# A change to a kernel

A Trainium2 kernel in raw Bass. Each change is traced through the code before it is run; then its result is given, and at the end why.

## The inputs

From the reference program:

~~~python
D_MODEL = 1024
BATCH = 1
SEQ = 512
DEPTH = 1
D_CONV = 1024
CONV_K = 31
D_RNN = 1280
LRU_HEADS = 16
LRU_BLOCK = D_RNN // LRU_HEADS
LRU_CONV_K = 4
LRU_C = 8.0
D_FF = ((int(math.ceil(8 * D_MODEL / 3)) + 255) // 256) * 256
IN_SPLITS = (2 * D_CONV, D_RNN, D_RNN, D_MODEL, D_MODEL)
D_IN = sum(IN_SPLITS)
EPS = 1e-6
D_FF_2 = 2816
N_MOD = 9
GLA_HEADS = 4
GLA_DK = D_MODEL // 2
GLA_DV = D_MODEL
GLA_HK = GLA_DK // GLA_HEADS
GLA_HV = GLA_DV // GLA_HEADS
GLA_RANK = 16
GLA_TAU = 16.0
GLA_CHUNK = 64
FOX_HEADS = 16
FOX_HD = D_MODEL // FOX_HEADS
FOX_W = FOX_HEADS * FOX_HD
Q_BLOCK = 128
SPLITS = (GLA_DK, GLA_DK, GLA_DV, GLA_RANK, GLA_DV, FOX_W, FOX_W, FOX_W, FOX_HEADS, D_MODEL, D_MODEL)
IN_COLS = 2 * GLA_DK + 2 * GLA_DV + GLA_RANK + 3 * FOX_W + FOX_HEADS + 2 * D_MODEL
_drawn_inputs = setup_inputs
def setup_inputs(seed=0):
    out = dict(first_inputs(seed))
    for name, value in second_inputs(seed + 1).items():
        if name != "x":
            out[name + "_2"] = value
    return out
def setup_inputs(seed=0):
    import zlib
    import numpy as np
    out = dict(_drawn_inputs(seed))
    spreads = {}
    factors = {'norm1_g': 4.742,
     'b_in': 2.683,
     'conv_dw_b': 10.443,
     'conv_ln_g': 28.54,
     'conv_ln_b': 29.64,
     'conv_b_out': 20.989,
     'lru_conv_b': 3.307,
     'lru_ba': 29.467,
     'lru_bx': 25.29,
     'norm2_g': 11.569,
     'norm_f_g': 2.668,
     'g_post_2': 3.064,
     'b_a_2': 4.912,
     'b_f_2': 52.408,
     'g_gla_2': 64.879,
     'w_pb_2': 4.3}
    for name, (base, spread) in spreads.items():
        noise = np.random.default_rng([zlib.crc32(name.encode()), seed]).standard_normal(out[name].shape)
        drawn = base * np.exp(spread * noise) if base else spread * noise
        out[name] = __import__('jax').numpy.asarray(drawn.astype(out[name].dtype))
    for name, factor in factors.items():
        out[name] = (out[name] * factor).astype(out[name].dtype)
    return out
~~~

## The kernel

This version passes the check below. Parts that the changes do not touch are left out, as marked.

~~~python
from contextlib import ExitStack
import concourse.bass as bass
from concourse import mybir
F32 = mybir.dt.float32
F32R = mybir.dt.float32r
I32 = mybir.dt.int32
U8 = mybir.dt.uint8
ACT = mybir.ActivationFunctionType
ALU = mybir.AluOpType
AX_X = mybir.AxisListType.X
ds = bass.ds
P = 128
T = 512
D = 1024
KD = D // P
D_RNN = 1280
KR = D_RNN // P
HEADS_LRU, LRU_BLOCK = 16, 80
TAPS, LTAPS = 31, 4
FF = 2816
FA, FB = 12, 10
PAD, LPAD = TAPS - 1, LTAPS - 1
EPS = 1e-6
GLA_HEADS, GLA_V = 4, 256
FOX_HEADS, FOX_HD = 16, 64
# ... lines 26 to 28 left out
RING, SRING, AHEAD = 8, 4, 3
ADA_SLOTS = 4
SOME = 4 * P
# ... lines 32 to 53 left out
LIES = [("win", 0, 72, 0), ("gates0", 0, 10, 104), ("ga", 0, 16, 72), ("gates1", 0, 10, 122), ("gb", 0, 16, 88),
# ... lines 55 to 57 left out
NCOLS = 0
for _n, _c in [("norm1_g", 8), ("b_in", 52), ("conv_dw_w", TAPS * 8), ("conv_dw_b", 8), ("conv_ln_g", 8),
               ("conv_ln_b", 8), ("conv_b_out", 8), ("lru_conv_w", LTAPS * 10), ("lru_conv_b", 10),
               ("lru_ba", 10), ("lru_bx", 10), ("lru_lambda", 10), ("norm2_g", 8), ("norm_f_g", 8),
               ("c_2", 8), ("b_ada_2", 72), ("g_pre_2", 24), ("g_post_2", 24), ("b_a_2", 4), ("g_gla_2", 8),
               ("b_f_2", 1)]:
    COLS[_n] = (NCOLS, _c)
    NCOLS += _c
# ... lines 66 to 72 stand in the diff
NORM = {n: i for i, n in enumerate(["n1", "ln", "n2", "nf", "post1", "post2", "post3"])}
GLA_FIRST, GLA_EXP_FIRST = ["bc", "kc", "d1"], ["eb", "ef1", "es1"]
GLA_IN = []
for _l in range(1, 8):
    GLA_IN += [f"k{_l}", f"q{_l}"] + (["d2"] if _l == 1 else []) + ([f"d{_l + 2}"] if _l < 6 else ["do"] if _l == 6 else [])
GLA_IN += [f"x{_n}" for _n in range(6)] + ["kd", "y"]
# ... lines 79 to 81 left out
GLA_EXP += ["eo", "ao"] + [f"sq{_n}" for _n in range(4)] + [f"on{_n}" for _n in range(4)]
GLA_MM = [f"m{_l}" for _l in range(8)] + ["o0", "o1", "pv0", "pv1"]
GLA_CP = ["ms"] + [f"c{_l}" for _l in range(8)] + ["ao"]
def build(nc, stream, ada, xT, cols_d, consts_d, masks_d, wa2_d, out, spill_ga, spill_gb, spill_rv):
    ctx = ExitStack()
    with ctx:
        def sb(name, shape, dt=F32):
            return ctx.enter_context(nc.sbuf_tensor(name, shape, dt))
        def sem(name):
            return ctx.enter_context(nc.semaphore(name))
        raw = sb("raw", [P, RING, SOME])
        whi = sb("whi", [P, SRING, SOME], F32R)
        wlo = sb("wlo", [P, SRING, SOME], F32R)
        a_hi = sb("a_hi", [P, KD, T], F32R)
        a_lo = sb("a_lo", [P, KD, T], F32R)
        b_hi = sb("b_hi", [P, FA, T], F32R)
        b_lo = sb("b_lo", [P, FA, T], F32R)
        U_ST, X_ST = PAD + T, LPAD + T
# ... lines 100 to 103 left out
        G = sb("G", [P, G_END])
        sq = sb("sq", [P, 2, T])
        tmp = sb("tmp", [P, 2, T])
        cols = sb("cols", [P, NCOLS])
        consts = sb("consts", [P, 2, P])
        ones = sb("ones", [P, P])
# ... lines 110 to 116 left out
        a5 = sb("a5", [P, T])
        ident = consts[:, 0, :]
        tri = consts[:, 1, :]
        def col(name, k):
            at, n = COLS[name]
            return cols[:, at + k:at + k + 1] if isinstance(k, int) else cols[:, ds(k + at, 1)]
        def tiles(at, n):
            return G[:, at:at + n * T].rearrange("p (n t) -> p n t", t=T)
        X = tiles(X0, KD)
        U = G[:, 0:XR0].rearrange("p (n t) -> p n t", t=U_ST)
        XR = G[:, XR0:X0].rearrange("p (n t) -> p n t", t=X_ST)
        RG = tiles(X0, KR)
        R5 = tiles(S0, 5)
# ... lines 130 to 134 left out
        ADA_SUM = G[:, KD * T + 2 * D:KD * T + 3 * D]
# ... lines 136 to 139 left out
        VA = G[:, 12 * T:20 * T].rearrange("p (n t) -> p n t", t=D)
        B0 = X0 + KD * T
        BC, KC, EE, EB, KQ, AD = (G[:, B0 + i * T:B0 + (i + 1) * T] for i in range(6))
# ... lines 143 to 153 left out
        PR, PT = tiles(B0, 2), tiles(B0 + 2 * T, 2)
# ... lines 155 to 164 left out
        SQ_FIRST = tiles(S0, KD)
# ... lines 166 to 168 left out
        bank = [ctx.enter_context(nc.psum_tensor(f"bank{i}", [P, T], F32)) for i in range(6)]
# ... lines 170 to 172 left out
        AUX, BCAST = bank[4], bank[5]
        A5 = [G[:, S0 + j * T:S0 + (j + 1) * T] for j in (6, 7, 8)] + [XR[:, KR, LPAD:X_ST], a5[:, :]]
        IG = [AUX[:, :], BCAST[:, :], G[:, S0 + 5 * T:S0 + 6 * T], sq[:, 0, :], sq[:, 1, :]]
        SQUARED, SCANNED = bank[6][:, :], bank[7][:, :]
        def conv_banks(m):
            return (AUX[:, :], BCAST[:, :]) if m in (1, 3) else (bank[6][:, :], bank[7][:, :])
# ... lines 179 to 183 left out
        evac = [sem(f"evac{i}") for i in range(4)]
        a_val, a_hi_w, opa = sem("a_val"), sem("a_hi_w"), sem("opa")
        b_val, b_hi_w, opb = sem("b_val"), sem("b_hi_w"), sem("opb")
        ld_x = [sem(f"ld_x_{i}") for i in range(4)]
        ld_c, ld_m, ld_w2, ld_ga, ld_x2 = (sem(f"ld_{n}") for n in ("c", "m", "w2", "ga", "x2"))
        ld_g2, ld_b2 = ([sem(f"ld_{n}2_{i}") for i in range(2)] for n in "gb")
        vchain = sem("vchain")
        achain = sem("achain")
        const_ready = sem("const_ready")
# ... lines 193 to 198 stand in the diff
        st_ready = sem("st_ready")
        bc_ready = sem("bc_ready")
        x_ready = sem("x_ready")
        stage_out = [sem("stage_out0"), sem("stage_out1")]
        conv_done = sem("conv_done")
        centred = sem("centred")
# ... lines 205 to 235 left out
            def next(self, ins):
                self.n += 1
                ins.then_inc(self.s, 1)
                self.eng.wait_ge(self.s, self.n if self.i is None else self.i * self.per + self.n)
# ... lines 240 to 251 left out
        def wait_used(eng, name, i, s):
            eng.wait_ge(used, i * per_turn(name)[0] + (PLAN[name][0] + s + 1 + SRING))
# ... lines 254 to 260 left out
        def wait_evac(eng, name, i, j):
            t = tile_no(name, j)
            eng.wait_ge(evac[t % 4], i * per_turn(name)[1] + (t // 4 + 2))
        def bank_of(name, j):
            return bank[tile_no(name, j) % 4]
# ... lines 266 to 269 left out
        def _(sp):
            def load(base, i, s, at=0):
# ... lines 272 to 274 left out
                sp.dma_start(raw[:, p % RING, :], src).then_inc(raw_landed[p % RING], 16)
# ... lines 276 to 283 left out
            def ada_run(gu, mod0, turns):
                base = PLAN[gu][0] + 8
                with sp.Fori(0, turns) as i:
                    for s in range(8):
                        load(base, i, s)
                        if s == 0 and mod0 == 0:
                            sp.wait_ge(used, PLAN["mix"][0] + 2 + SRING)
# ... lines 291 to 308 left out
        def _(pool):
# ... lines 310 to 321 left out
            def add_up(norm, k):
                pool.wait_ge(sq_ready, 8 * norm + k + 1)
                if k == 1:
                    pool.tensor_tensor(SQ_ACC, sq[:, 0, :], sq[:, 1, :], ALU.add).then_inc(sq_summed, 2)
                else:
                    pool.wait_ge(sq_summed, 8 * norm + k)
                    pool.tensor_tensor(SQ_ACC, SQ_ACC, sq[:, k % 2, :], ALU.add).then_inc(sq_summed, 1)
# ... lines 329 to 353 left out
        def _(act):
            own = Steps(act, achain)
            def split(name, i, s):
                p = PLAN[name][0] + s
                if isinstance(i, int) and p + 8 * i >= NPANELS:
                    return
                n = per_turn(name)[0]
                act.wait_ge(raw_landed[p % RING], i * (16 * n // RING) + (p // RING + 1) * 16)
                act.wait_ge(used, i * n + (p + 1))
                act.activation(whi[:, p % SRING, :], raw[:, p % RING, :], ACT.Copy).then_inc(hi_done, 1)
            def tick(name, i, s, n=2):
                for x in range(s, s + n):
                    split(name, i, x + AHEAD)
            def square(norm, k, value):
                if 8 * norm + k - 1 > 0:
                    act.wait_ge(sq_summed, 8 * norm + k - 1)
                act.activation(sq[:, k % 2, :], value, ACT.Square).then_inc(sq_ready, 1)
            def first_square(k, value):
                act.activation(SQ_FIRST[:, k, :], value, ACT.Square).then_inc(sq_ready, 1)
# ... lines 373 to 377 left out
            def round_a(fill, val, shift=None, name=None):
                for k in range(KD):
                    if k in (0, 5, 6, 7):
                        tick(name, 0, max(k - 4, 0), 1)
                    act.wait_ge(a_val, val + k + 1)
                    if shift is None:
                        act.activation(a_hi[:, k, :], tmp[:, k % 2, :], ACT.Copy).then_inc(a_hi_w, 1)
                    else:
                        act.activation(a_hi[:, k, :], tmp[:, k % 2, :], ACT.Identity, bias=shift(k)).then_inc(a_hi_w, 1)
# ... lines 387 to 389 left out
            def wide_tick(name, i, j, begun=0):
                tick(name, i, *((begun, 5 - begun) if j == 0 else (4 + j, 1)))
# ... lines 392 to 396 left out
            def gates_turn(name, i, begun=0):
                for pr in range(2):
                    wide_tick(name, i, 2 * pr, begun)
                    wait_used(act, name, i, 4 + 2 * pr)
                    wait_evac(act, name, i, 2 * pr + 1 - 4)
                    act.activation(SIL[:, pr, :], bank_of(name, 2 * pr)[:, :], ACT.Silu)\
                       .then_inc(evac_of(name, 2 * pr), 1)
                    wide_tick(name, i, 2 * pr + 1)
                    wait_evac(act, name, i, 2 * pr + 1)
                    act.activation(b_hi[:, ds(i * 2 + pr, 1), :].rearrange("p a t -> p (a t)"), tmp[:, pr, :],
                                   ACT.Copy).then_inc(b_hi_w, 1)
            def ffn_down(name, K, norm, copy):
                for m in range(KD):
                    packed_tick(name, m, K)
                    if copy:
                        wait_used(act, name, 0, ((m + 1) * K - 1) // 4)
                        act.activation(Y[:, m, :], bank_of(name, m)[:, :], ACT.Copy).then_inc(evac_of(name, m), 1)
                    if norm is not None:
                        wait_evac(act, name, 0, m)
                        square(norm, m, (X if norm in (NORM["n2"], NORM["nf"]) else Y)[:, m, :])
                    if norm == NORM["post1"]:
                        weighted_square(0, m)
            def ffn(n, norm):
                ffn_gates(f"gu{n}a", FA // 2, 4)
# ... lines 421 to 443 stand in the diff
                    act.wait_ge(conv_done, m if m == 5 else m - 1)
                even, odd = conv_banks(m)
# ... lines 446 to 456 stand in the diff
                    act.activation(R5[:, pr, :], bank[2 * pr + 1][:, :], ACT.Sigmoid,
                                   bias=col("b_in", 4 * i + 2 * pr + 1)).then_inc(evac[2 * pr + 1], 1)
            for t in range(16, 16 + 2 * KR):
                m = (t - 16) % KR
                wide_tick("win", t // 4, t % 4)
                wait_used(act, "win", t // 4, 4 + t % 4)
                act.activation(XR[:, m + 1, LPAD:X_ST] if t < 16 + KR else RG[:, m, :], bank[t % 4][:, :],
                               ACT.Identity if t < 16 + KR else ACT.Gelu_apprx_tanh, bias=col("b_in", t))\
                   .then_inc(evac[t % 4], 1)
                if t in (19, 29):
                    begin_taps(4 if t == 19 else 5)
            def lru_gates(half):
                name = f"gates{half}"
                for o in range(10):
                    m, w = o // 2, o % 2
                    n = 5 * half + m
                    tick(name, 0, o, 1)
                    wait_used(act, name, 0, o)
                    if o == 1 and not half:
                        act.wait_ge(opb, FILL_B["xb"] + KR)
# ... lines 477 to 480 left out
                    act.activation(IG[m] if w else R5[:, m, :], bank_of(name, o)[:, :], ACT.Sigmoid,
                                   bias=col("lru_bx" if w else "lru_ba", n)).then_inc(evac_of(name, o), 1)
            def lru_decay(half, some):
                for m in some:
                    n = 5 * half + m
                    wait_evac(act, f"gates{half}", 0, 2 * m)
                    act.activation(A5[m], R5[:, m, :], ACT.Exp, scale=lru_c[:, 0, n:n + 1]).then_inc(achain, 1)
                    own.n += 1
                    act.wait_ge(achain, own.n)
                    act.activation(R5[:, m, :], R5[:, m, :], ACT.Tanh, scale=lru_c[:, 1, n:n + 1]).then_inc(decay, 1)
            def lru_root(half):
                for m in range(5):
                    act.wait_ge(var_ready, 5 * half + m + 1)
                    act.activation(R5[:, m, :], R5[:, m, :], ACT.Sqrt).then_inc(root, 1)
# ... lines 495 to 511 left out
            wait_evac(act, "win", 0, 12)
            wait_evac(act, "win", 0, 14)
# ... lines 514 to 549 left out
            for s in range(k_panels(KR, KD)):
                tick("lruo", 0, s, 1)
                if s == 1:
                    for j in range(2):
                        act.wait_ge(stage_out[j], 16 * KD // 2)
                    act.wait_ge(opb, FILL_B["yb"] + KR)
                    act.dma_start(GA[:, :, :], spill_ga).then_inc(ld_ga, 16)
                    act.dma_start(X[:, :, :], xT).then_inc(ld_x2, 16)
# ... lines 558 to 579 left out
            for t in range(8):
                wide_tick("qka", t // 4, t % 4, 4 if t == 0 else 0)
                wait_used(act, "qka", t // 4, 4 + t % 4)
                act.activation(QK[:, t % 4 * 2 + t // 4, :], bank_of("qka", t)[:, :], ACT.Copy,
                               scale=float(P) ** -0.5 if t < 4 else 1.0).then_inc(evac_of("qka", t), 1)
# ... lines 585 to 629 left out
            with act.Fori(0, GLA_HEADS) as i:
# ... lines 631 to 643 left out
                for label in GLA_EXP:
# ... lines 645 to 661 left out
                    else:
# ... lines 663 to 666 left out
                        else:
                            wait_in("y")
                            ins = act.activation(ONH[:, ds(i, 1), arg, :].rearrange("p a e -> p (a e)"), out_ps, ACT.Copy,
                                                 scale=small[:, 6, arg:arg + 1])
# ... lines 671 to 687 left out
            def keep_qk(j):
                wait_used(act, "qkb", 0, 2 * j + 1)
                to = (KH if j % 2 else QH)[j // 2 % 2]
                for e in range(2):
                    ins = act.activation(to[ROWS[e], e, :], bank_of("qkb", j)[ROWS[e], :], ACT.Copy,
                                         scale=1.0 if j % 2 else FOX_HD ** -0.5)
                ins.then_inc(evac_of("qkb", j), 1)
            def fox_exp(u):
# ... lines 696 to 698 left out
                act.activation(PR[:, u % 2, 0:n], bank[6 + u % 2][:, 0:n], ACT.Exp,
                               bias=small[:, 6, u % 4:u % 4 + 1], accum_out=small[:, 5, u % 4:u % 4 + 1])\
# ... lines 701 to 778 left out
        def _(pe):
            def panel(name, i, s, ks, out_ps, ops, first, last, q0=0, done=True, ready=None):
                p = PLAN[name][0] + s
                pe.wait_ge(lo_done, i * per_turn(name)[0] + (p + 1 + RING))
                hi, lo = ops
                for q, k in enumerate(ks):
                    if ready:
                        pe.wait_ge(ready[0], ready[1] + k + 1)
                    c = slice((q0 + q) * P, (q0 + q + 1) * P)
                    w_hi, w_lo = whi[:, p % SRING, c], wlo[:, p % SRING, c]
                    pe.matmul(out_ps, w_hi, hi[:, k, :], start=first and q == 0, stop=False)
                    pe.matmul(out_ps, w_lo, hi[:, k, :], start=False, stop=False)
                    mm = pe.matmul(out_ps, w_hi, lo[:, k, :], start=False, stop=last and q == len(ks) - 1)
                if done:
                    mm.then_inc(used, 1)
            def bank_free(name, i, j):
                t = tile_no(name, j)
                pe.wait_ge(evac[t % 4], i * per_turn(name)[1] + (t // 4 + 1))
            OPA, OPB = (a_hi, a_lo), (b_hi, b_lo)
            def tile8(name, i, j, ops, ready, fill, wait_ops):
                bank_free(name, i, j)
                for h in range(2):
                    if wait_ops:
                        pe.wait_ge(ready, fill + 4 * h + 4)
# ... lines 803 to 807 left out
            def wide_turn(name, i, ops, ready, fill, halves=(0, 1), beside=None):
                for h in halves:
                    for j in range(4):
                        if h == 0:
                            bank_free(name, i, j)
                        panel(name, i, 4 * h + j, range(4 * h, 4 * h + 4), bank_of(name, j)[:, :], ops, h == 0, h == 1,
                              ready=(ready, fill) if j == 0 else None)
                        if beside:
                            beside(4 * h + j)
            def first_turn(name, ops, ready, fill, beside=None):
                for k in range(2):
                    for j in range(4):
                        if k == 0:
                            bank_free(name, 0, j)
                        panel(name, 0, j, (k,), bank_of(name, j)[:, :], ops, k == 0, False, q0=k, done=False,
                              ready=(ready, fill) if j == 0 else None)
                for j in range(4):
                    panel(name, 0, j, (2, 3), bank_of(name, j)[:, :], ops, False, False, q0=2,
                          ready=(ready, fill) if j == 0 else None)
                wide_turn(name, 0, ops, ready, fill, (1,))
            def wide_stage(name, ops, ready, fill, turns, later=0):
                if not later:
                    first_turn(name, ops, ready, fill)
                with pe.Fori(max(later, 1), turns) as i:
                    wide_turn(name, i, ops, ready, fill)
            def tile_packed(name, m, K, ops, ready, fill, beside=None):
                bank_free(name, 0, m)
                k = 0
                while k < K:
                    f = m * K + k
                    n = min(4 - f % 4, K - k)
                    if m == 0:
                        pe.wait_ge(ready, fill + k + n)
                    panel(name, 0, f // 4, range(k, k + n), bank_of(name, m)[:, :], ops, k == 0, k + n == K,
                          q0=f % 4, done=(f + n) % 4 == 0)
# ... lines 843 to 845 left out
            def sum_tile(k, value, done):
                for tt in range(4):
                    mm = pe.matmul(AUX[:, tt:tt + 1], value[:, tt * P:(tt + 1) * P], ones[:, 0:1],
                                   start=(k == 0 and tt == 0), stop=(k == KD - 1 and tt == 3), skip_group_check=True)
                if done is not None:
                    mm.then_inc(done, 1)
            def sum_up(norm):
                pe.wait_ge(sq_summed, 8 * norm + KD - 1)
                sum_tile(0, SQ_ACC, None)
                sum_square(norm, KD - 1)
            def sum_square(norm, k):
                pe.wait_ge(sq_ready, 8 * norm + k + 1)
                sum_tile(k, sq[:, k % 2, :], sq_summed)
            def sum_at(sums, at, value, first=False):
                for tt in range(4):
                    mm = pe.matmul(sums[:, at + tt:at + tt + 1], value[:, tt * P:(tt + 1) * P], ones[:, 0:1],
                                   start=first and tt == 0, stop=tt == 3, skip_group_check=True)
                return mm
            def sums_between(b, norm):
                pe.wait_ge(sq_summed, 8 * norm + KD - 1)
                sum_at(AUX, 0, SQ_ACC, True)
                pe.wait_ge(cross_ready, 3 * b + 2)
                sum_at(bank[6], 0, BA, True)
                sum_at(bank[6], 4, CA)
                pe.wait_ge(sq_ready, 8 * norm + KD)
                sum_at(AUX, 0, sq[:, (KD - 1) % 2, :]).then_inc(sq_summed, 1)
                pe.wait_ge(cross_ready, 3 * b + 3)
                sum_at(bank[6], 4, CROSS[:, (KD - 1) % 2, :])
                pe.wait_ge(gsq_ready, KD * (b + 1))
                sum_at(bank[6], 0, GSQ[:, (KD - 1) % 2, :]).then_inc(between, 1)
            def two_roots(n):
                keep_warm(12)
                broadcast(n, src=ROOT1)
# ... lines 879 to 891 stand in the diff
                    mm = pe.matmul(AUX[:, 2 * tt:2 * tt + 2], sq[:, k % 2, tt * P:(tt + 1) * P], one_g2[:, k, :],
                                   start=(k == 0 and tt == 0), stop=(k == KD - 1 and tt == 3), skip_group_check=True)
                mm.then_inc(sq_summed, 1)
            def keep_warm(n):
                for _ in range(n):
                    pe.matmul(bank[7][:, 0:P], ones[:, :], ones[:, :], start=True, stop=True)
            def broadcast(n, src=small[:, 1, 0:4], dst=BCAST, warm=0):
                keep_warm(warm)
                pe.wait_ge(st_ready, n)
                for j in range(4):
                    mm = pe.matmul(dst[:, j * P:(j + 1) * P], src[:, j:j + 1].to_broadcast([P, P]), ident,
                                   start=j == 0, stop=j == 3, skip_group_check=True)
                mm.then_inc(bc_ready, 1)
            def ffn(n, norm, ada_mods, fill):
                for half, K in (("a", FA), ("b", FB)):
# ... lines 907 to 909 left out
                    if with_ada:
                        m0 = 0 if half == "a" else 6
                        def ada_sum(turns_done):
                            pe.wait_ge(ada_used, turns_done * 8 + (8 * m0 + ADA_SLOTS))
                            for j in range(8):
                                mm = pe.matmul(AUX[:, 8 + j:9 + j], ADA_SUM[:, j * P:(j + 1) * P], ones[:, 0:1],
                                               start=(j == 0), stop=(j == 7), skip_group_check=True)
                            mm.then_inc(ada_psum, 1)
# ... lines 918 to 921 left out
                        with pe.Fori(1, with_ada) as i:
                            wide_turn(name, i, OPA, opa, fill, beside=lambda n: ada_sum(i) if n == 2 else None)
                        ada_sum(with_ada)
                    if turns > with_ada:
                        first = 0 if half == "a" and not with_ada else 1
                        if not first:
                            first_turn(name, OPA, opa, fill)
                        with pe.Fori(max(with_ada, 1 - first), turns) as i:
                            wide_turn(name, i, OPA, opa, fill)
                    name = f"dn{n}{half}"
                    for m in range(KD):
                        tile_packed(name, m, K, OPB, opb, FILL_B[f"ffn{n}{half}"])
                        if n == 1 and half == "b" and m:
                            sum_both(m - 1)
                if n == 1:
                    sum_both(KD - 1)
                elif n == 2:
                    sums_between(0, norm)
                else:
# ... lines 941 to 950 stand in the diff
                    m = o // 2
                    ks = [k for k in (m - 1, m, m + 1) if 0 <= k < 5]
                    bank_free(name, 0, o)
                    pe.wait_ge(opb, FILL_B["xb"] + 5 * half + ks[-1] + 1)
                    panel(name, 0, o, [5 * half + k for k in ks], bank_of(name, o)[:, :], OPB, True, True,
                          q0=ks[0] - m + 1)
            lru_gates(0)
            for i in range(2):
                wide_turn("ga", i, OPA, opa, FILL_A["h1"])
            lru_gates(1)
            for i in range(2):
                wide_turn("gb", i, OPA, opa, FILL_A["h1"])
            def statistics(p):
# ... lines 964 to 968 left out
                if p == 4:
                    pe.wait_ge(ix_done, KR)
# ... lines 971 to 981 left out
                tile8("mix", 0, m, OPB, opb, FILL_B["mix"], m == 0)
# ... lines 983 to 991 left out
            def row_panel(name, i, k, ops):
# ... lines 993 to 995 left out
                for j in range(4):
# ... lines 997 to 1003 left out
                    mm = pe.matmul(out_ps, lo[:, k, c], w_hi, start=False, stop=k == KD - 1)
                mm.then_inc(used, 1)
# ... lines 1006 to 1018 left out
            with pe.Fori(0, GLA_HEADS) as i:
# ... lines 1020 to 1034 left out
                for c in range(4):
                    cc = slice(c * P, (c + 1) * P)
                    mm = pe.matmul(bank[6][:, cc], KC[:, cc], q_h[:, cc], start=True, stop=True)
                mm.then_inc(gla_mm, 1)
                for l in range(1, 8):
# ... lines 1040 to 1042 left out
                    for c in range(4):
                        cc = slice(c * P, (c + 1) * P)
                        mm = pe.matmul(bank[6 + l % 2][:, cc], KQ[:, cc], KQ[:, cc], start=True, stop=True)
                    mm.then_inc(gla_mm, 1)
# ... lines 1047 to 1061 left out
                for t in range(4):
                    out_ps = bank[4 + t // 2][:, t % 2 * GLA_V:(t % 2 + 1) * GLA_V]
                    for j in range(t + 1):
                        a = AD[:, t * P:(t + 1) * P] if j == t else AO[:, place[j, t] * P:(place[j, t] + 1) * P]
                        mm = pe.matmul(out_ps, a, VA[:, j, ds(i * GLA_V, GLA_V)], start=j == 0, stop=j == t)
# ... lines 1067 to 1079 left out
            def qk_half(q):
# ... lines 1081 to 1083 left out
                panel("qkb", 0, q // 2, (k, k + 1), bank_of("qkb", j)[:, :], OPA, k == 0, k == 6, q0=k % 4,
                      done=q % 2 == 1)
# ... lines 1086 to 1095 left out
            for m in range(KD):
# ... lines 1097 to 1100 left out
                for t in range(4):
                    mm = pe.transpose(bank[4 + m % 2][:, t * P:(t + 1) * P],
# ... lines 1103 to 1110 left out
            def turned(u):
# ... lines 1112 to 1115 left out
                for j in range(u // 2 % 4 + 1):
                    c = slice(j * P, (j + 1) * P)
                    mm = pe.transpose(bank[4 + u % 2][:, c], PR[:, u % 2, c], ident)
                mm.then_inc(fox_t, 1)
            for s in range(STEPS):
# ... lines 1121 to 1136 left out
                for j in range(t + 1):
                    for e in range(2):
                        mm = pe.matmul(bank_of("heads", p)[e * FOX_HD:(e + 1) * FOX_HD, t * P:(t + 1) * P],
# ... lines 1140 to 1150 left out
        def _(dve):
            own = Steps(dve, vchain)
            stat = [0]
            filled = {"a": 0, "b": 0}
# ... lines 1155 to 1180 left out
            def lo_a(fill, k, shift=None):
                dve.wait_ge(a_hi_w, FILL_A[fill] + k + 1)
                if shift is None:
                    ins = dve.tensor_tensor(a_lo[:, k, :], tmp[:, k % 2, :], a_hi[:, k, :].bitcast(F32), ALU.subtract)
                else:
                    ins = dve.scalar_tensor_tensor(out=a_lo[:, k, :], in0=tmp[:, k % 2, :], scalar=shift(k),
                                                   in1=a_hi[:, k, :].bitcast(F32), op0=ALU.add, op1=ALU.subtract)
                ins.then_inc(opa, 1)
            def operand_a(fill, scale, shift=None):
                for k in range(KD + 1):
                    if k < KD:
                        if k > 1:
                            dve.wait_ge(opa, FILL_A[fill] + k - 1)
                        dve.scalar_tensor_tensor(out=tmp[:, k % 2, :], in0=X[:, k, :], scalar=scale(k), in1=BCAST[:, :],
                                                 op0=ALU.mult, op1=ALU.mult).then_inc(a_val, 1)
                    if k:
                        lo_a(fill, k - 1, shift)
                filled["a"] = FILL_A[fill] + KD
# ... lines 1199 to 1209 left out
            def gate_pair(name, i, pr, at):
                wait_evac(dve, name, i, 2 * pr)
                wait_used(dve, name, i, 5 + 2 * pr)
                dve.wait_ge(opb, i * 2 + (at + pr - 1))
                dve.tensor_tensor(tmp[:, pr, :], SIL[:, pr, :], bank_of(name, 2 * pr + 1)[:, :], ALU.mult)\
                   .then_inc(evac_of(name, 2 * pr + 1), 1)
                dve.wait_ge(b_hi_w, i * 2 + (at + pr + 1))
                dve.tensor_tensor(b_lo[:, ds(i * 2 + pr, 1), :].rearrange("p a t -> p (a t)"), tmp[:, pr, :],
                                  b_hi[:, ds(i * 2 + pr, 1), :].rearrange("p a t -> p (a t)").bitcast(F32),
                                  ALU.subtract).then_inc(opb, 1)
# ... lines 1220 to 1250 left out
            def ffn(n, with_ada):
                for half, K in (("a", FA), ("b", FB)):
# ... lines 1253 to 1285 left out
                    for m in range(KD):
                        if n > 1 and half == "a":
                            break
                        acc = X if n == 1 else Y
# ... lines 1290 to 1292 left out
                        dve.tensor_tensor(acc[:, m, :], acc[:, m, :], bank_of(name, m)[:, :], ALU.add)\
# ... lines 1294 to 1296 left out
            dve.memset(ones[:, :], 1.0).then_inc(vchain, 1)
            own.n += 1
            dve.wait_ge(vchain, 1)
            for s, n in ((lo_done, RING), (used, SRING), (ada_used, ADA_SLOTS)):
                dve.memset(small[:, 4, 0:1], 0.0).then_inc(s, n)
                dve.wait_ge(s, n)
            assert PLAN["qkb"][1] % 4 == 0
            for s in evac:
# ... lines 1305 to 1316 stand in the diff
            dve.wait_ge(ld_m, 16)
# ... lines 1318 to 1325 stand in the diff
            own.next(dve.tensor_scalar(w2, e, 2.0, None, ALU.add))
            own.next(dve.reciprocal(acc, w2))
            own.next(dve.tensor_tensor(w, e, acc, ALU.mult))
            own.next(dve.tensor_tensor(w2, w, w, ALU.mult))
            own.next(dve.tensor_scalar(acc, w2, 1.0 / 17, 1.0 / 15, ALU.mult, ALU.add))
            for n in (13, 11, 9, 7, 5, 3, 1):
                own.next(dve.tensor_tensor(acc, acc, w2, ALU.mult))
                own.next(dve.tensor_scalar(acc, acc, 1.0 / n, None, ALU.add))
            own.next(dve.scalar_tensor_tensor(out=acc, in0=acc, scalar=2.0, in1=w, op0=ALU.mult, op1=ALU.mult))
            lam = cols[:, COLS["lru_lambda"][0]:COLS["lru_lambda"][0] + KR]
            own.next(dve.tensor_scalar(w, lam, -1.0, 0.0, ALU.mult, ALU.max))
            own.next(dve.tensor_tensor(w, w, acc, ALU.add))
            own.next(dve.tensor_scalar(lru_c[:, 0, :], w, -8.0, None, ALU.mult))
            own.next(dve.tensor_scalar(lru_c[:, 1, :], w, 8.0, None, ALU.mult))
            def conv_taps(m, lo, hi):
                dst = U[:, m, PAD:U_ST]
                even, odd = conv_banks(m)
                for k in range(lo, hi):
# ... lines 1344 to 1347 left out
                    src, wk = U[:, m + 1, k:k + T], col("conv_dw_w", 8 * k + m)
                    acc = odd if k % 2 else even
                    if k == 0:
                        ins = dve.tensor_scalar(acc, src, wk, col("conv_dw_b", m), ALU.mult, ALU.add)
                    elif k == 1:
                        ins = dve.tensor_scalar(acc, src, wk, None, ALU.mult)
                    else:
                        ins = dve.scalar_tensor_tensor(out=tmp[:, 0, :] if k == TAPS - 2 else acc, in0=src, scalar=wk,
                                                       in1=acc, op0=ALU.mult, op1=ALU.add)
                    own.behind(ins)
                    if k == TAPS - 1:
                        own.all()
                        dve.tensor_tensor(dst, even, tmp[:, 0, :], ALU.add).then_inc(conv_done, 1)
                        dve.wait_ge(conv_done, m + 1)
            def conv_run(lo, hi):
                for m in range(lo // TAPS, -(-hi // TAPS)):
# ... lines 1364 to 1374 stand in the diff
            def lru_conv(m):
                wait_evac(dve, "win", 0, 16 + m)
                dst, acc = XR[:, m, LPAD:X_ST], bank[4 + m % 2][:, :]
                for k in range(LTAPS):
                    src = XR[:, m + 1, k:k + T]
                    if k == 0:
                        ins = dve.tensor_scalar(acc, src, col("lru_conv_w", m), col("lru_conv_b", m), ALU.mult, ALU.add)
                    else:
                        ins = dve.scalar_tensor_tensor(out=dst if k == LTAPS - 1 else acc, in0=src,
                                                       scalar=col("lru_conv_w", KR * k + m), in1=acc,
# ... lines 1385 to 1391 stand in the diff
                    n = 5 * half + m
                    wait_evac(dve, f"gates{half}", 0, 2 * m + 1)
                    dve.tensor_tensor(XR[:, n, LPAD:X_ST], XR[:, n, LPAD:X_ST], IG[m], ALU.mult).then_inc(ix_done, 1)
            def lru_variance(half):
                for m in range(5):
                    dve.wait_ge(decay, 5 * half + m + 1)
# ... lines 1398 to 1400 left out
                    dve.scalar_tensor_tensor(out=R5[:, m, :], in0=SQUARED, scalar=1.0, in1=R5[:, m, :],
                                             op0=ALU.add, op1=ALU.mult).then_inc(var_ready, 1)
                dve.wait_ge(var_ready, 5 * half + 5)
            def lru_scan(half):
                for m in range(5):
                    n = 5 * half + m
                    xr = XR[:, n, LPAD:X_ST]
                    dve.wait_ge(root, n + 1)
                    dve.wait_ge(ix_done, n + 1)
                    own.next(dve.tensor_tensor(SQUARED, xr, R5[:, m, :], ALU.mult))
                    if n:
                        dve.wait_ge(opb, FILL_B["yb"] + n)
                    own.next(dve.tensor_tensor_scan(SCANNED, A5[m], SQUARED, 0.0, ALU.mult, ALU.add))
# ... lines 1414 to 1420 stand in the diff
                lru_conv(m)
            conv_taps(5, 0, TAPS)
            lru_input(0)
            lru_variance(0)
            conv_taps(6, 0, TAPS)
            lru_scan(0)
# ... lines 1427 to 1429 left out
            filled["b"] = FILL_B["yb"] + KR
            conv_taps(7, 0, TAPS)
            def gate_recurrent(m):
                wait_used(dve, "lruo", 0, ((m + 1) * KR - 1) // 4)
                wait_evac(dve, "gb", m // 4, m % 4)
                dve.tensor_tensor(GB[:, m, :], bank_of("lruo", m)[:, :], GB[:, m, :], ALU.mult)\
                   .then_inc(evac_of("lruo", m), 1)
            dve.wait_ge(mean_summed, 1)
            dve.tensor_scalar(small[:, 1, 0:4], AUX[:, 0:4], 1.0 / D, None, ALU.mult).then_inc(st_ready, 1)
# ... lines 1439 to 1441 left out
            for k in range(KD):
                dve.tensor_tensor(U[:, k, PAD:U_ST], U[:, k, PAD:U_ST], BCAST[:, :], ALU.subtract).then_inc(centred, 1)
            gate_recurrent(1)
            norm_stat(NORM["ln"])
            for k in range(KD + 1):
                if k < KD:
                    if k > 1:
                        dve.wait_ge(opa, FILL_A["u2"] + k - 1)
                    dve.scalar_tensor_tensor(out=tmp[:, k % 2, :], in0=U[:, k, PAD:U_ST], scalar=col("conv_ln_g", k),
                                             in1=BCAST[:, :], op0=ALU.mult, op1=ALU.mult).then_inc(a_val, 1)
                if k:
                    dve.wait_ge(u_silu, k)
                    dve.tensor_copy(a_hi[:, k - 1, :], tmp[:, (k - 1) % 2, :]).then_inc(a_hi_w, 1)
# ... lines 1455 to 1462 left out
            for m in range(KD + 1):
                if m < KD:
                    if m > 1:
                        dve.wait_ge(opb, FILL_B["mix"] + m - 1)
                    wait_used(dve, "convo", 0, 2 * m + 1)
                    dve.scalar_tensor_tensor(out=tmp[:, m % 2, :], in0=bank_of("convo", m)[:, :], scalar=col("conv_b_out", m),
                                             in1=GA[:, m, :], op0=ALU.add, op1=ALU.mult).then_inc(evac_of("convo", m), 1)
                    wait_evac(dve, "convo", 0, m)
                    wait_evac(dve, "lruo", 0, m)
                    dve.tensor_tensor(tmp[:, m % 2, :], tmp[:, m % 2, :], GB[:, m, :], ALU.add).then_inc(b_val, 1)
                if m:
                    dve.wait_ge(b_hi_w, FILL_B["mix"] + m)
                    dve.tensor_tensor(b_lo[:, m - 1, :], tmp[:, (m - 1) % 2, :], b_hi[:, m - 1, :].bitcast(F32),
                                      ALU.subtract).then_inc(opb, 1)
            filled["b"] = FILL_B["mix"] + KD
            dve.wait_ge(ld_x2, 16)
            for m in range(KD):
                wait_used(dve, "mix", 0, 2 * m + 1)
                dve.tensor_tensor(X[:, m, :], X[:, m, :], bank_of("mix", m)[:, :], ALU.add)\
                   .then_inc(evac_of("mix", m), 1)
# ... lines 1483 to 1485 left out
            dve.wait_ge(sq_summed, 8 * (NORM["nf"] + 1))
# ... lines 1487 to 1503 left out
            def residual(b):
                for k in range(KD + 1):
# ... lines 1506 to 1515 left out
                    if k:
                        dve.tensor_tensor(X[:, k - 1, :], X[:, k - 1, :], Y[:, k - 1, :], ALU.add).then_inc(x_ready, 1)
            def roots(b, norm):
                dve.wait_ge(sq_summed, 8 * (norm + 1))
# ... lines 1520 to 1813 left out
def kernel(**inputs):
# ... lines 1815 to 1845 left out
    b_in = v["b_in"][0]
# ... lines 1847 to 1858 left out
    cols = np.concatenate(columns, 1)
# ... lines 1860 to 1878 left out
~~~

## The check

Each version is built for the chip and then run in the instruction-level simulator with its race detector on. The run must end, and the outputs must be finite and agree with the reference within bounds. A version can fail by a data race, a semaphore race, a deadlock, NaN or inf, wrong values, a read of memory that it has not written, or a refusal by the build. The simulator fills memory that was never written with NaN and refuses most reads of bytes that still belong to an earlier tile.

## Change 1, to the kernel above

~~~diff
--- before.py
+++ after.py
@@ -66,7 +66,7 @@
 FILL_A = {n: 8 * i for i, n in enumerate(["h1", "u2", "hf1", "hf2", "hmix2", "ob", "hf3"])}
 FILL_B = {}
 _b = 0
-for _n, _c in [("xb", 10), ("yb", 10), ("mix", 8), ("ffn1a", FA), ("ffn1b", FB), ("ffn2a", FA), ("ffn2b", FB), ("oa", 8),
+for _n, _c in [("raw", 8), ("xb", 10), ("yb", 10), ("mix", 8), ("ffn1a", FA), ("ffn1b", FB), ("ffn2a", FA), ("ffn2b", FB), ("oa", 8),
                ("merged", 8), ("ffn3a", FA), ("ffn3b", FB)]:
     FILL_B[_n] = _b
     _b += _c
@@ -193,6 +193,7 @@
         sq_ready = sem("sq_ready")
         sq_summed = sem("sq_summed")
         pair_ready = sem("pair_ready")
+        ld_cols, raw_scaled = sem("ld_cols"), sem("raw_scaled")
         gsq_ready, gsq_added, cross_ready, between = (sem(n) for n in ("gsq_ready", "gsq_added", "cross_ready", "between"))
         conv_added = sem("conv_added")
         mean_summed = sem("mean_summed")
@@ -421,23 +422,36 @@
                 ffn_down(f"dn{n}a", FA, None, n > 1)
                 ffn_gates(f"gu{n}b", FB // 2)
                 ffn_down(f"dn{n}b", FB, norm, False)
+            act.dma_start(cols[:, :], cols_d).then_inc(ld_cols, 16)
             for j in range(4):
                 act.dma_start(X[:, 2 * j:2 * j + 2, :], xT[:, 2 * j:2 * j + 2, :]).then_inc(ld_x[j], 16)
             act.dma_start(consts[:, :, :], consts_d).then_inc(ld_c, 16)
-            act.dma_start(cols[:, :], cols_d).then_inc(ld_c, 16)
             act.dma_start(G[:, 0:8 * P], masks_d.rearrange("p a b -> p (a b)")).then_inc(ld_m, 16)
             act.wait_ge(const_ready, 1)
+            act.wait_ge(ld_cols, 16)
             for k in range(KD):
                 if k % 2 == 0:
                     act.wait_ge(ld_x[k // 2], 16)
+                act.activation(b_hi[:, k, :], X[:, k, :], ACT.Copy, scale=col("norm1_g", k)).then_inc(b_hi_w, 1)
+                if k < 4:
+                    split("win", 0, k)
+            for k in range(KD):
                 first_square(k, X[:, k, :])
-            act.wait_ge(ld_c, 32)
+            tick("win", 0, 1, 4)
+            def first_sigmoid(pr):
+                act.wait_ge(raw_scaled, 2 * pr + 2)
+                act.activation(R5[:, pr, :], bank[2 * pr + 1][:, :], ACT.Sigmoid, bias=col("b_in", 2 * pr + 1))\
+                   .then_inc(evac[2 * pr + 1], 1)
+            for k in range(KD):
+                if k in (2, 6):
+                    first_sigmoid(k // 4)
+                act.wait_ge(a_val, k + 1)
+                act.activation(a_hi[:, k, :], tmp[:, k % 2, :], ACT.Copy).then_inc(a_hi_w, 1)
+                if k in (1, 3, 5):
+                    tick("win", 0, 5 + k // 2, 1)
             own.next(act.activation(lru_t[:, 0, :], cols[:, COLS["lru_lambda"][0]:COLS["lru_lambda"][0] + KR], ACT.Abs))
             act.activation(lru_t[:, 1, :], lru_t[:, 0, :], ACT.Exp, scale=-1.0).then_inc(lam_e, 1)
             act.activation(small[:, 7, 0:8], cols[:, COLS["c_2"][0]:COLS["c_2"][0] + 8], ACT.Silu).then_inc(silc, 1)
-            for s in range(AHEAD):
-                split("win", 0, s)
-            round_a("h1", 0, name="win")
             def begin_taps(m):
                 act.wait_ge(evac[2 * (m % 2)], m // 2 + 2)
                 if m >= 2:
@@ -446,11 +460,11 @@
                 act.activation(even, U[:, m + 1, 0:T], ACT.Identity, scale=col("conv_dw_w", m), bias=col("conv_dw_b", m))\
                    .then_inc(first_taps, 1)
                 act.activation(odd, U[:, m + 1, 1:1 + T], ACT.Copy, scale=col("conv_dw_w", 8 + m)).then_inc(first_taps, 1)
-            for i in range(4):
+            for i in range(1, 4):
                 for pr in range(2):
                     for j in range(2 * pr, 2 * pr + 2):
-                        wide_tick("win", i, j, 0 if i else 4)
-                    if i and not pr:
+                        wide_tick("win", i, j)
+                    if not pr:
                         begin_taps(i)
                     wait_used(act, "win", i, 5 + 2 * pr)
                     wait_evac(act, "win", i, 2 * pr - 4)
@@ -879,13 +893,6 @@
                 keep_warm(14)
                 broadcast(n + 1, src=ROOT2, dst=bank[6])
                 keep_warm(22)
-            def sum_pairs():
-                for j in range(4):
-                    pe.wait_ge(pair_ready, j + 1)
-                    for tt in range(4):
-                        mm = pe.matmul(AUX[:, tt:tt + 1], SQ_FIRST[:, 2 * j, tt * P:(tt + 1) * P], ones[:, 0:1],
-                                       start=(j == 0 and tt == 0), stop=(j == 3 and tt == 3), skip_group_check=True)
-                    mm.then_inc(sq_summed, 2)
             def sum_both(k):
                 pe.wait_ge(sq_ready, 8 * NORM["nf"] + k + 1)
                 for tt in range(4):
@@ -941,10 +948,23 @@
                     sum_up(norm)
             pe.wait_ge(const_ready, 1)
             keep_warm(14)
-            sum_pairs()
-            broadcast(1, warm=8)
-            keep_warm(10)
-            wide_stage("win", OPA, opa, FILL_A["h1"], 9)
+            raw = (opb, FILL_B["raw"])
+            for ks in ((0,), (1,), (2, 3)):
+                for j in range(4):
+                    if ks[0] == 0:
+                        bank_free("win", 0, j)
+                    panel("win", 0, j, ks, bank_of("win", j)[:, :], OPB, ks[0] == 0, False, q0=ks[0], done=ks[0] == 2,
+                          ready=raw if j == 0 else None)
+            pe.wait_ge(pair_ready, KD - 1)
+            for tt in range(4):
+                mm = pe.matmul(AUX[:, tt:tt + 1], SQ_FIRST[:, 0, tt * P:(tt + 1) * P], ones[:, 0:1], start=tt == 0,
+                               stop=tt == 3, skip_group_check=True)
+            mm.then_inc(sq_summed, 8)
+            for j in range(4):
+                panel("win", 0, 4 + j, range(4, 8), bank_of("win", j)[:, :], OPB, False, True, ready=raw if j == 0 else None)
+                if j == 0:
+                    broadcast(1)
+            wide_stage("win", OPA, opa, FILL_A["h1"], 9, later=1)
             def lru_gates(half):
                 name = f"gates{half}"
                 for o in range(10):
@@ -1305,12 +1325,11 @@
                 dve.memset(small[:, 4, 0:1], 0.0).then_inc(s, 1)
                 dve.wait_ge(s, 1)
             dve.memset(small[:, 5, 0:1], 0.0).then_inc(const_ready, 1)
-            dve.wait_ge(ld_c, 32)
-            for s in ld_x:
-                dve.wait_ge(s, 16)
-            for j in range(4):
-                dve.wait_ge(sq_ready, 2 * j + 2)
-                dve.tensor_tensor(SQ_FIRST[:, 2 * j, :], SQ_FIRST[:, 2 * j, :], SQ_FIRST[:, 2 * j + 1, :], ALU.add).then_inc(pair_ready, 1)
+            dve.wait_ge(ld_cols, 16)
+            for k in range(KD):
+                dve.wait_ge(b_hi_w, FILL_B["raw"] + k + 1)
+                dve.scalar_tensor_tensor(out=b_lo[:, k, :], in0=X[:, k, :], scalar=col("norm1_g", k),
+                                         in1=b_hi[:, k, :].bitcast(F32), op0=ALU.mult, op1=ALU.subtract).then_inc(opb, 1)
             own.next(dve.memset(one_g2[:, :, 0:1], 1.0))
             g = cols[:, COLS["norm_f_g"][0]:COLS["norm_f_g"][0] + KD]
             own.next(dve.tensor_tensor(one_g2[:, :, 1], g, g, ALU.mult))
@@ -1318,8 +1337,37 @@
             own.next(dve.tensor_copy(masks[:, :, :].rearrange("p a b -> p (a b)"), G[:, 0:8 * P]))
             own.next(dve.memset(U[:, :, 0:PAD], 0.0))
             own.next(dve.memset(XR[:, :, 0:LPAD], 0.0))
+            for k in range(1, KD):
+                dve.wait_ge(sq_ready, k + 1)
+                dve.tensor_tensor(SQ_FIRST[:, 0, :], SQ_FIRST[:, 0, :], SQ_FIRST[:, k, :], ALU.add).then_inc(pair_ready, 1)
+                dve.wait_ge(pair_ready, k)
+            dve.wait_ge(ld_c, 16)
             norm_stat(NORM["n1"])
-            operand_a("h1", lambda k: col("norm1_g", k))
+            def scale_first(j):
+                wait_used(dve, "win", 0, 4 + j)
+                dve.tensor_tensor(bank[j][:, :], bank[j][:, :], a5[:, :], ALU.mult).then_inc(raw_scaled, 1)
+            def gated(m):
+                i, j = m // 2, m % 2
+                dve.wait_ge(evac[2 * j + 1], i + 2)
+                dve.scalar_tensor_tensor(out=U[:, m + 1, PAD:U_ST], in0=bank[2 * j][:, :], scalar=col("b_in", 2 * m),
+                                         in1=R5[:, j, :], op0=ALU.add, op1=ALU.mult).then_inc(evac[2 * j], 1)
+                dve.wait_ge(evac[2 * j], i + 2)
+            for k in range(KD + 1):
+                if k < KD:
+                    if k > 1:
+                        dve.wait_ge(opa, FILL_A["h1"] + k - 1)
+                    dve.scalar_tensor_tensor(out=tmp[:, k % 2, :], in0=X[:, k, :], scalar=col("norm1_g", k), in1=BCAST[:, :],
+                                             op0=ALU.mult, op1=ALU.mult).then_inc(a_val, 1)
+                if k:
+                    lo_a("h1", k - 1)
+                if k == 1:
+                    own.next(dve.tensor_copy(a5[:, :], BCAST[:, :]))
+                if k in (1, 5):
+                    scale_first(k // 2)
+                    scale_first(k // 2 + 1)
+                if k in (3, 7):
+                    gated(k // 4)
+            filled["a"] = FILL_A["h1"] + KD
             dve.wait_ge(lam_e, 1)
             w, w2, acc = (lru_t[:, r, :] for r in (0, 2, 3))
             e = lru_t[:, 1, :]
@@ -1364,11 +1412,9 @@
                     conv_taps(m, max(lo - m * TAPS, 0), min(hi - m * TAPS, TAPS))
             taps = 0
             for m in range(KD):
-                i, j = m // 2, m % 2
-                dve.wait_ge(evac[2 * j + 1], i + 2)
-                dve.scalar_tensor_tensor(out=U[:, m + 1, PAD:U_ST], in0=bank[2 * j][:, :], scalar=col("b_in", 2 * m),
-                                         in1=R5[:, j, :], op0=ALU.add, op1=ALU.mult).then_inc(evac[2 * j], 1)
-                dve.wait_ge(evac[2 * j], i + 2)
+                j = m % 2
+                if m > 1:
+                    gated(m)
                 more = 5 * TAPS if m == KD - 1 else taps + (20 if j else 6)
                 conv_run(taps, more)
                 taps = more
@@ -1385,7 +1431,7 @@
                                                        op0=ALU.mult, op1=ALU.add)
                     own.next(ins)
                 dve.tensor_copy(b_hi[:, m, :], dst).then_inc(b_hi_w, 1)
-                dve.wait_ge(b_hi_w, m + 1)
+                dve.wait_ge(b_hi_w, FILL_B["xb"] + m + 1)
                 dve.tensor_tensor(b_lo[:, m, :], dst, b_hi[:, m, :].bitcast(F32), ALU.subtract).then_inc(opb, 1)
             def lru_input(half):
                 for m in range(5):
@@ -1414,7 +1460,7 @@
                     dve.tensor_tensor(SCANNED, SCANNED, RG[:, n, :], ALU.mult).then_inc(lru_done, 1)
                     dve.wait_ge(lru_done, n + 1)
                     dve.tensor_copy(b_hi[:, n, :], SCANNED).then_inc(b_hi_w, 1)
-                    dve.wait_ge(b_hi_w, KR + n + 1)
+                    dve.wait_ge(b_hi_w, FILL_B["yb"] + n + 1)
                     dve.tensor_tensor(b_lo[:, n, :], SCANNED, b_hi[:, n, :].bitcast(F32), ALU.subtract).then_inc(opb, 1)
                 dve.wait_ge(opb, FILL_B["yb"] + 5 * half + 5)
             for m in range(KR):
~~~

### Trace

1. Hunks in order.
   - FILL_B gains "raw" with 8 entries in front, so "xb" moves from 0 to 8, "yb" to 18 and "mix" to 28.
   - Two semaphores are added, `ld_cols` and `raw_scaled`.
   - ACT: the `cols` DMA comes first on its own semaphore. ACT then writes `b_hi` 0..7 from X, runs splits 0..3, the squares, splits 4..7, `first_sigmoid`, the `a_hi` loop and then the lambda and silu work. The sigmoid loop starts at i = 1.
   - PE: `sum_pairs` goes. Turn 0 of "win" uses OPB, with one sum into AUX and `broadcast(1)` in the middle. `wide_stage` starts at turn 1.
   - DVE: `b_lo` 0..7, serial sum into SQ_FIRST[:, 0], `scale_first` on banks 0..3 in place, `gated(0)` and `gated(1)` early, a copy of BCAST into `a5`.
   - Two `b_hi_w` waits are rewritten with FILL_B.

2. Is `cols` or `consts` read before it lands? ACT waits `ld_cols` 16 before `scale=col("norm1_g", k)`, and DVE waits it before `b_lo`. Each DMA has its own semaphore, so the count 16 is full completion. `ident` in `consts` is read by PE in `broadcast(1)` after `st_ready` 1, and DVE waits `ld_c` 16 before `norm_stat`. ld_c now tops out at 16; both printed waits for 32 are gone. The Pool lines are left out, so any `ld_c` wait there cannot be checked.

3. Raw operands. ACT waits `ld_x[k // 2]`, writes `b_hi[:, k]` (F32R, Copy with a pointer scale, as in `begin_taps`) and increments `b_hi_w` to k+1. DVE waits `FILL_B["raw"] + k + 1` = k+1, so X and `b_hi` are both ordered, then opb becomes k+1. PE waits opb 1 for k = 0, 2 for k = 1, 3 and 4 for (2, 3), and 5..8 for panel 4. The other j follow on the same queue. Slots 0..7 lie inside FA = 12.

4. PE groups. Bank j gets start at ks (0,) only, because `first` is `ks[0] == 0`; weight columns are q0 = 0, 1, 2..3 within panel j. Panel 4+j uses q0 = 0, k 4..7, with stop at the end. AUX (bank 4) and BCAST (bank 5) starts clear other banks only. `done` is set for panels 0..3 at ks (2, 3), then for 4..7: eight increments of `used`, as before. `wide_stage` with later=1 runs `Fori(1, 9)`, so all nine turns exist. The local name `raw` in the PE function hides the SBUF tensor, but printed PE code reads only `whi` and `wlo`.

5. Split counts. Old splits before turn 1: 0..2, then 3, 4, 5, 6 in `round_a`, 7 at j = 0, and 8, 9, 10. New: 0..3; `tick("win", 0, 1, 4)` gives x+3 = 4..7; k = 1, 3, 5 give 8, 9, 10. The same eleven, none twice. Turn 1 begins with `tick(1, 0, 5)`, panels 11..15.

6. Deadlock? Split 4 waits `used` 5, which is panel 0 done; this needs opb 4, from ACT's first loop and DVE, both already issued. Split 7 waits panel 3. Squares precede these ticks, so `pair_ready` 7 can be reached without them. PE's sum waits `pair_ready` 7, then panel 4 waits on split 4. `broadcast(1)` waits `st_ready`, which follows `sq_summed` 8. ACT k = 0 waits `a_val` 1 from DVE after the broadcast. Split 8 at k = 1 waits panel 4, already past. Split 9 needs panel 5, split 10 needs panel 6; splits 5 and 6 are issued. No loop here.

7. DVE against ACT in the mixed loop. At k = 1 DVE issues `a_val` 2, `lo_a` waits `a_hi_w` 1, then the `a5` copy, then `scale_first(0)` and `(1)` wait for panels 4 and 5. `raw_scaled` becomes 2. ACT at k = 2 waits exactly 2 before waiting `a_val` 3. DVE k = 2 waits opa 1 and gives `a_val` 3, then waits `a_hi_w` 2, given by ACT k = 1. At k = 3, `gated(0)` waits evac[1] 2, from `first_sigmoid(0)` at ACT k = 2. At k = 5 banks 2 and 3 are scaled to `raw_scaled` 4; ACT k = 6 waits 4; DVE k = 7 `gated(1)` waits evac[3] 2. All forward. At k = 8, `lo_a(7)` waits `a_hi_w` 8, from ACT k = 7 after `a_val` 8.

8. Same-engine read after write on Vector: a missing semaphore can give stale data. Does `gated(0)` read bank 0 after its own scaling? It waits evac[1], incremented by ACT after `raw_scaled` 2, which counts both scalings. `gated(1)` goes likewise through 4. The `a5` copy is waited through `own.next`. Serial SQ_FIRST adds wait `pair_ready, k` each trip. `tensor_tensor` on bank j takes one PSUM input with `a5` in SBUF, and writes fp32, so it is legal.

9. Aliasing. R5 and SQ_FIRST both start at S0. `first_sigmoid(0)` overwrites SQ_FIRST[:, 0], which PE summed. The sigmoid follows `raw_scaled` 2, which follows panels 4 and 5, issued after the sum; the Trainium skill's TensorE page says matmuls complete in program order. R5[:, 1] overwrites SQ_FIRST[:, 1], whose DVE read was closed by `pair_ready`. The masks staged in G[:, 0:1024] overlap U tile 1; `gated(0)` comes after `own.next` of the mask copy. The PAD columns are also memset under `own.next`.

10. BCAST and AUX as convolution accumulators. `begin_taps(1)` writes AUX and BCAST from ACT after evac[2] 2. DVE's last BCAST read is the k = 7 multiply, counted by `a_val` 8, which ACT has waited for. The AUX statistics were read before `st_ready`. PE's opening keep_warm into bank 7 precedes everything; the `warm=8` of `broadcast(1)` and the `keep_warm(10)` after it are removed. Bank conflicts on 0..3: PE's turn 1 waits evac[j] 2, which comes after sigmoid or gated, hence after scaling.

11. Reuse of `b_hi`. `lru_conv(0)` writes it after `wait_evac` of win tile 16, far beyond raw panels, so PE's reads are past. It waits `FILL_B["xb"] + m + 1` = 9 for m = 0, and "yb" gives 19 for n = 0: 8 + 10 + 1. Printed opb waits all use FILL_B. ACT's `b_hi_w` increments all finish before DVE adds any, since DVE waited 8.

12. `silc` and `lam_e` now come after the `a_hi` loop. DVE waits `lam_e` only after its own loop. Any `silc` wait would be in lines left out; the printed adaptive work sits in the ffn stage. Values: scaling token columns by the inverse root after the matmul and adding `b_in` afterwards equals the old order, and `gated(m)` for m > 1 keeps the rest.

13. Weighing. No printed fault remains. The riskiest new access is the in-place scaling of PSUM followed by `gated` on the same engine and the sigmoid over SQ_FIRST's bytes, closed by `act.wait_ge(raw_scaled, 2 * pr + 2)` with `dve.wait_ge(evac[2 * j + 1], i + 2)`. Residual risk lies in unprinted `silc`, `ld_c` or literal count waits. The forecast is a pass.

Verdict before the run: it passes the check (chance of passing: 82 in 100).

### Result

The version passed the check.

## Why change 1 passed

A near version failed with a data race:

~~~text
RaceCondition: Single-core race (core 0)
READ(b_hi) without proper synchronization with prior op WRITE(b_hi) which is DVE instruction #248, but this READ is only synchronized with DVE instructions through #247.
Prior Instruction I-13542 : DVE TensorCopy wait:S[vchain]>=190 out=[dt.float32r@b_hi_set:[[6144, 128], [1, 512]]] in=[dt.float32@G_set+4881:[[20271, 128], [1, 512]]]  update:S[b_hi_w]++1
Current Instruction I-13544 : DVE TensorTensor wait:S[b_hi_w]>=1 out=[dt.float32r@b_lo_set:[[6144, 128], [1, 512]]] in=[dt.float32@G_set+4881:[[20271, 128], [1, 512]], dt.float32@b_hi_set:[[6144, 128], [1, 512]]] op=AluOpType.subtract  update:S[opb]++1
~~~

From that version to this one:

~~~diff
--- before.py
+++ after.py
@@ -1432,5 +1432,5 @@
                     own.next(ins)
                 dve.tensor_copy(b_hi[:, m, :], dst).then_inc(b_hi_w, 1)
-                dve.wait_ge(b_hi_w, m + 1)
+                dve.wait_ge(b_hi_w, FILL_B["xb"] + m + 1)
                 dve.tensor_tensor(b_lo[:, m, :], dst, b_hi[:, m, :].bitcast(F32), ALU.subtract).then_inc(opb, 1)
             def lru_input(half):
@@ -1461,5 +1461,5 @@
                     dve.wait_ge(lru_done, n + 1)
                     dve.tensor_copy(b_hi[:, n, :], SCANNED).then_inc(b_hi_w, 1)
-                    dve.wait_ge(b_hi_w, KR + n + 1)
+                    dve.wait_ge(b_hi_w, FILL_B["yb"] + n + 1)
                     dve.tensor_tensor(b_lo[:, n, :], SCANNED, b_hi[:, n, :].bitcast(F32), ALU.subtract).then_inc(opb, 1)
                 dve.wait_ge(opb, FILL_B["yb"] + 5 * half + 5)
~~~

The easiest place to break is the reuse of `b_hi_w`. Hunk 3 has ACT raise it once for each of the 8 raw tiles, so it stands at 8 before `lru_conv(0)` copies into `b_hi`. A DVE wait must therefore count those 8. `FILL_B["xb"] + m + 1` gives 9 for m = 0, reached only by that copy. `FILL_B["yb"] + n + 1` gives 19 for n = 0, with 18 already counted.

The near version kept `m + 1`. Its message shows `wait:S[b_hi_w]>=1` on the TensorTensor I-13544 that reads `b_hi`, right behind the TensorCopy I-13542 that writes it. Old increments meet 1, so the read is synchronized only through DVE #247, while the copy is #248. The other old wait, `KR + n + 1`, is 11 at n = 0 against 18 already counted; likely the same race, but not run, since the first one stopped the simulator.

The rule behind the message: a DVE read of what DVE wrote needs a wait or an explicit drain from which its own writer's completion follows. The Trainium skill's VectorE page agrees that program order and the DRAIN do not make such a read safe, and reports a stale tail on trn2. In the kernel before the change the first fill was "xb" at 0, which made `m + 1` exact.

The trace in hindsight. Step 11 decided it, with 9 and 19, both recounted correctly; it did not say that the old constants would be met early.

Step 11 could not confirm "Printed opb waits all use FILL_B" from the print: `gate_pair` waits `i * 2 + (at + pr - 1)`, with `at` set in left-out lines. It is false in "ACT's `b_hi_w` increments all finish before DVE adds any": that holds for the 8 raw ones, while `gates_turn` on ACT increments `b_hi_w` later.

Step 13 ranked the PSUM scaling as riskiest, whereas the near version broke at the `b_hi_w` wait. The doubts about unprinted `silc`, `ld_c` and literal count waits (steps 2, 12, 13) rested on left-out lines; the pass settles them for the simulator only.

To carry over. When a change adds increments to a counting semaphore ahead of its existing users, recompute every later wait on it, same-engine waits between a write and its read included, because a threshold that is too low is met by the older increments.
